# A change to a kernel

A Trainium2 kernel in Tile. Each change is traced through the code before it is run; then its result is given, and at the end why.

## The inputs

From the reference program:

~~~python
D_MODEL = 1024
BATCH = 1
SEQ = 512
DEPTH = 1
SG_WIDTH = 512
SG_GROUPS = 8
SG_GROUP_DIM = SG_WIDTH // SG_GROUPS
CHUNK = 128
CV_WIDTH = 512
CV_KERNEL = 31
SB_HEADS = 8
SB_HEAD_DIM = 64
SB_WIDTH = SB_HEADS * SB_HEAD_DIM
Q_BLOCK = 128
N_BRANCH = 3
D_FF = 2816
FFN_KERNEL = 3
IN_COLS = 2 * SG_WIDTH + 2 * CV_WIDTH + 3 * SB_WIDTH + N_BRANCH * D_MODEL
EPS = 1e-6
D_RNN = 1024
N_RNN_BLOCKS = 8
RNN_BLOCK = D_RNN // N_RNN_BLOCKS
CONV_WIDTH = 4
LRU_C = 8.0
HEAD_DIM = 64
N_Q_HEADS = 16
N_KV_HEADS = 4
Q_PER_KV = N_Q_HEADS // N_KV_HEADS
D_ATTN = N_Q_HEADS * HEAD_DIM
D_KV = N_KV_HEADS * HEAD_DIM
WINDOW = 128
BLOCK = 128
ROPE_DIM = HEAD_DIM // 4
ROPE_THETA = 500000.0
NORM_EPS = 1e-6
OFF_RNN_X = 0
OFF_RNN_G = OFF_RNN_X + D_RNN
OFF_Q = OFF_RNN_G + D_RNN
OFF_K = OFF_Q + D_ATTN
OFF_V = OFF_K + D_KV
OFF_ATTN_G = OFF_V + D_KV
OFF_MERGE_R = OFF_ATTN_G + D_ATTN
OFF_MERGE_A = OFF_MERGE_R + D_MODEL
D_IN = OFF_MERGE_A + D_MODEL
_drawn_inputs = setup_inputs
def setup_inputs(seed=0):
    out = dict(first_inputs(seed))
    for name, value in second_inputs(seed + 1).items():
        if name != "x":
            out[name + "_2"] = value
    return out
def setup_inputs(seed=0):
    import zlib
    import numpy as np
    out = dict(_drawn_inputs(seed))
    spreads = {}
    factors = {'sg_ln_g': 4.952,
     'sg_ln_b': 4.713,
     'cv_ln_g': 2.93,
     'cv_ln_b': 3.515,
     'q_norm_g': 7.554,
     'k_norm_g': 7.9,
     'norm_g_2': 8.0,
     'conv_b_2': 5.558,
     'lru_b_a_2': 42.343,
     'lru_b_x_2': 35.286,
     'attn_sinks_2': 38.72,
     'final_norm_g_2': 8.086}
    for name, (base, spread) in spreads.items():
        noise = np.random.default_rng([zlib.crc32(name.encode()), seed]).standard_normal(out[name].shape)
        drawn = base * np.exp(spread * noise) if base else spread * noise
        out[name] = __import__('jax').numpy.asarray(drawn.astype(out[name].dtype))
    for name, factor in factors.items():
        out[name] = (out[name] * factor).astype(out[name].dtype)
    return out
~~~

## The kernel

This version passes the check below.

~~~python
from contextlib import ExitStack
import concourse.bass as bass
import concourse.tile as tile
from concourse import mybir
from concourse._compat import with_exitstack
from concourse.masks import make_identity
F32 = mybir.dt.float32
F32R = mybir.dt.float32r
BF16 = mybir.dt.bfloat16
AF = mybir.ActivationFunctionType
ALU = mybir.AluOpType
P = 128
T = 512
D = 1024
KT = D // P
NT = T // P
NFF = 22
EPS = 1e-6
NEG = -1e30
CONV_LATE = 1200
URGENT = 300
CH = 8
C_U, C_V, C_P, C_G = 0, 512, 1024, 1536
C_Q, C_K, C_VV, C_GATE = 2048, 2560, 3072, 3584
B_U, B_GR, B_Q, B_K, B_V, B_GA, B_MR, B_MA = 0, 1024, 2048, 3072, 3328, 3584, 4608, 5632
def _tile_cols(base, m):
    return list(range(base + m * P, base + (m + 1) * P))
def _head_perm(base, m):
    kvp, j = divmod(m, 4)
    h0, h1 = (2 * kvp) * 4 + j, (2 * kvp + 1) * 4 + j
    return [base + h0 * 64 + e for e in range(64)] + [base + h1 * 64 + e for e in range(64)]
def weight_plan():
    plan = []
    def rows(k):
        return list(range(k * P, (k + 1) * P))
    def add(name, ks, cols):
        for k in ks:
            plan.append((name, rows(k), cols))
    K8, K4 = range(8), range(4)
    for base in (C_V, C_VV):
        for k in K8:
            for m in range(4):
                add("w_in", [k], _tile_cols(base, m))
    for m in range(4):
        add("w_in", K8, _tile_cols(C_G, m))
        add("w_in", K8, _tile_cols(C_P, m))
    for base in (C_U, C_Q, C_K):
        for m in range(4):
            add("w_in", K8, _tile_cols(base, m))
    for br, nm in enumerate(("w_a_out", "w_b_out")):
        for m in range(8):
            add("w_in", K8, _tile_cols(C_GATE + br * D, m))
            add(nm, K4, _tile_cols(0, m))
        for m in range(8 if br == 0 else 0):
            add("w_in", K8, _tile_cols(C_GATE + 2 * D, m))
    for m in range(8):
        add("w_c_out", K4, _tile_cols(0, m))
    for m in range(8):
        add("w_out", K8, _tile_cols(0, m))
    for m in range(NFF):
        add("w_up", K8, _tile_cols(0, m))
        add("w_up", K8, _tile_cols(0, m + NFF))
    for m in range(8):
        add("w_down", range(NFF), _tile_cols(0, m))
    for k in K8:
        for m in range(2):
            add("w_in_2", [k], _tile_cols(B_V, m))
    for m in range(2):
        add("w_in_2", K8, _tile_cols(B_K, m))
    for base in (B_Q, B_GA):
        for m in range(8):
            add("w_in_2", K8, _head_perm(base, m))
    for m in range(9):
        if m < 8:
            add("w_in_2", K8, _tile_cols(B_U, m))
            add("w_in_2", K8, _tile_cols(B_GR, m))
        if m > 0:
            plan.append(("lru_w_a_2", m - 1, None))
            plan.append(("lru_w_x_2", m - 1, None))
    for m in range(8):
        add("w_in_2", K8, _tile_cols(B_MR, m))
        add("w_rnn_out_2", K8, _tile_cols(0, m))
    for m in range(8):
        add("w_in_2", K8, _tile_cols(B_MA, m))
        for k in K8:
            plan.append(("w_attn_out_2", _head_perm(0, k), _tile_cols(0, m)))
    for m in range(8):
        add("w_o_2", K8, _tile_cols(0, m))
    return plan
N_CHUNK = len(weight_plan()) // CH
_PRM = [
    ("ln1_g", 8), ("b_gate", 24), ("cv_w", 124), ("cv_b", 4), ("cv_ln_g", 4), ("cv_ln_b", 4),
    ("q_norm_g", 1), ("k_norm_g", 1), ("ln2_g", 8), ("ffn_conv_w", 132), ("ffn_conv_b", 44),
    ("norm_g_2", 8), ("conv_w_2", 32), ("conv_b_2", 8), ("lru_b_a_2", 8), ("lru_b_x_2", 8),
    ("lru_lambda_2", 8), ("final_norm_g_2", 8),
]
PO, _n = {}, 0
for _k, _c in _PRM:
    PO[_k] = _n
    _n += _c
N_PRM = _n
@with_exitstack
def tile_hybrid_two_block(ctx, tc, xT, wts, prm_d, row_d, sgw_d, rope_d, sink_d, out):
    nc = tc.nc
    V, A, G, PE = nc.vector, nc.scalar, nc.gpsimd, nc.tensor
    const = ctx.enter_context(tc.tile_pool(name="const", bufs=1))
    wp = ctx.enter_context(tc.tile_pool(name="wp", bufs=3))
    pm = ctx.enter_context(tc.tile_pool(name="pm", bufs=4, space=bass.MemoryType.PSUM))
    cnt = [0]
    def nm(s):
        cnt[0] += 1
        return f"{s}{cnt[0]}"
    def bank(tag="mm"):
        return pm.tile([P, 512], F32, tag=tag, name=nm(tag))
    raw, conv = {}, {}
    def w_load(c):
        if c < N_CHUNK and c not in raw:
            raw[c] = wp.tile([P, CH * P], F32, tag="raw", bufs=2, name=f"raw{c}")
            if c == 0:
                for q in (slice(0, 512), slice(512, 1024)):
                    nc.sync.dma_start(out=raw[c][:, q], in_=wts[c][:, q])
            else:
                nc.sync.dma_start(out=raw[c], in_=wts[c])
    def w_split(c):
        if c < N_CHUNK and c not in conv:
            w_load(c)
            if c < N_CHUNK - 5:
                h = wp.tile([P, CH * P], F32R, tag="wh", name=f"wh{c}")
                l = wp.tile([P, CH * P], F32R, tag="wl", name=f"wl{c}")
            else:
                g = grp()
                h, l = (g[:, q : q + 2].rearrange("p a b -> p (a b)") for q in (0, 2))
            step = 512 if c == 0 else CH * P
            for o in range(0, CH * P, step):
                A.copy(out=h[:, o : o + step], in_=raw[c][:, o : o + step])
                V.tensor_tensor(
                    out=l[:, o : o + step], in0=raw[c][:, o : o + step],
                    in1=h[:, o : o + step].bitcast(F32), op=ALU.subtract,
                )
            conv[c] = (h, l)
    wpos = [0]
    def take(n, width=P):
        res = []
        for _ in range(n * P // width):
            c, o = divmod(wpos[0], CH)
            if o == 0 or not res:
                for cc in range(c, c + 3):
                    w_split(cc)
                for cc in range(c, c + 5):
                    w_load(cc)
            h, l = conv[c]
            res.append((h[:, o * P : o * P + width], l[:, o * P : o * P + width]))
            wpos[0] += width // P
        return res
    lanes, clk = {"a": [], "b": []}, {"t": 0, "credit": 0.0, "rate": 1.0, "a": 2, "b": 1}
    def add_bg(gen, lane="a"):
        task = [gen, 0, lane]
        lanes[lane].append(task)
        return task
    def step(task):
        cost, delay = next(task[0], (0, None))
        if delay is None:
            lanes[task[2]].remove(task)
        else:
            task[1] = clk["t"] + delay
        clk["credit"] -= cost
    def tick():
        clk["t"] += 1
        clk["credit"] = min(clk["credit"] + clk["rate"], 2 * clk["rate"] + 1)
        while clk["credit"] > 0:
            todo = [x for k in lanes for x in lanes[k][: clk[k]] if x[1] <= clk["t"]]
            if not todo:
                break
            step(todo[0])
    def finish(*tasks):
        for task in tasks:
            while task in lanes[task[2]]:
                step(task)
    spool = ctx.enter_context(tc.tile_pool(name="sums", bufs=1))
    dp = ctx.enter_context(tc.tile_pool(name="dram", bufs=1, space=bass.MemoryType.DRAM))
    spill = [dp.tile([P, T], F32, name=f"spill{m}") for m in range(KT)]
    prm = const.tile([P, N_PRM], F32, name="prm")
    n0 = PO["b_gate"]
    A.dma_start(out=prm[:, 0:n0], in_=prm_d[:, 0:n0])
    onesD = const.tile([P, P], F32, name="onesD")
    V.memset(onesD, 1.0 / D)
    onesDr = const.tile([P, P], F32R, name="onesDr")
    V.tensor_copy(out=onesDr, in_=onesD)
    ident = const.tile([P, P], F32, name="ident")
    make_identity(nc, ident)
    identB = const.tile([P, P], BF16, name="identB")
    V.tensor_copy(out=identB, in_=ident)
    zero = const.tile([P, 1], F32, name="zero")
    V.memset(zero, 0.0)
    eps = const.tile([P, 8], F32, name="eps")
    for i in range(8):
        V.memset(eps[:, i : i + 1], (i + 1) * EPS)
    gp = ctx.enter_context(tc.tile_pool(name="gp", bufs=14))
    def grp(dt=F32R):
        return gp.tile([P, 4, T], dt, tag="g", name=nm("g"))
    class Area:
        def __init__(self, name, **bufs):
            self.es = ExitStack()
            self.pool = self.es.enter_context(tc.tile_pool(name=name, bufs=1, reuse_waits="tile"))
            self.bufs = bufs
        def tile(self, shape, dt=F32, tag="t"):
            return self.pool.tile(shape, dt, tag=tag, bufs=self.bufs[tag], name=nm(tag))
        def tmp(self, dt=F32):
            return self.tile([P, T], dt)
        def close(self):
            self.es.close()
    area = [None]
    def tmp(dt=F32):
        return area[0].tmp(dt)
    def urgent():
        return tc.high_priority(offset=URGENT)
    def pr(name, i=0):
        return prm[:, PO[name] + i : PO[name] + i + 1]
    def split(src, h, l, eng="a"):
        if eng == "a":
            A.copy(out=h, in_=src)
        else:
            V.tensor_copy(out=h, in_=src)
        V.tensor_tensor(out=l, in0=src, in1=h.bitcast(F32), op=ALU.subtract)
    def mm3(ps, l, r, start, stop):
        (lh, ll), (rh, rl) = l, r
        PE.matmul(ps, lhsT=lh, rhs=rh, start=start, stop=False)
        PE.matmul(ps, lhsT=lh, rhs=rl, start=False, stop=False)
        PE.matmul(ps, lhsT=ll, rhs=rh, start=False, stop=stop)
    def project(acts, n=None, tag="mm"):
        n = n or len(acts)
        ps = bank(tag)
        w = take(n)
        for k in range(n):
            mm3(ps, w[k], acts[k], k == 0, k == n - 1)
            if k % 4 == 3:
                tick()
        return ps
    def split_eps(src, h, l, times=1):
        A.activation(h, src, AF.Identity, bias=eps[:, times - 1 : times])
        V.scalar_tensor_tensor(
            out=l, in0=src, scalar=times * EPS, in1=h.bitcast(F32), op0=ALU.add, op1=ALU.subtract
        )
    def rsqrt(y, v, scale=1.0, tag="t"):
        A.activation(y, v, AF.Abs_reciprocal_sqrt, scale=scale)
        t = area[0].tile([P, v.shape[-1]], F32, tag)[0 : v.shape[0]]
        V.scalar_tensor_tensor(out=t, in0=y, scalar=-0.5 * scale, in1=y, op0=ALU.mult, op1=ALU.mult)
        V.tensor_tensor(out=t, in0=t, in1=v, op=ALU.mult)
        V.scalar_tensor_tensor(out=y, in0=t, scalar=1.5, in1=y, op0=ALU.add, op1=ALU.mult)
    def mean_sq(S, tok=False, tag="aux", times=8):
        n = S.shape[-1]
        sh, sl = tmp(F32R)[:, 0:n], tmp(F32R)[:, 0:n]
        if times:
            split_eps(S, sh, sl, times)
        else:
            split(S, sh, sl)
        ps = bank(tag)[:, 0:n]
        PE.matmul(ps, lhsT=onesDr, rhs=sh, start=True, stop=False)
        PE.matmul(ps, lhsT=onesDr, rhs=sl, start=False, stop=True)
        if not tok:
            return ps, None
        pt = bank(tag)
        for i in range(NT):
            c = slice(i * P, (i + 1) * P)
            PE.matmul(pt[:, 2 * i : 2 * i + 2], lhsT=sh[:, c], rhs=onesDr[:, 0:2], start=True, stop=False)
            PE.matmul(pt[:, 2 * i : 2 * i + 2], lhsT=sl[:, c], rhs=onesDr[:, 0:2], start=False, stop=True)
        return ps, pt
    def rms_r(ps):
        y = tmp()[:, 0 : ps.shape[-1]]
        rsqrt(y, ps)
        return y
    def rms_tok(pt):
        y = area[0].tile([P, 2 * NT], F32, "s")
        rsqrt(y, pt[:, 0 : 2 * NT], tag="s")
        return y
    def scaled_parts(x, g, h, l):
        A.activation(h, x, AF.Identity, scale=g)
        V.scalar_tensor_tensor(
            out=l, in0=x, scalar=g, in1=h.bitcast(F32), op0=ALU.mult, op1=ALU.subtract
        )
    def pieces(hs, ls):
        return [(hs[k // 4][:, k % 4], ls[k // 4][:, k % 4]) for k in range(4 * len(hs))]
    def split_all(srcs):
        res = pieces([grp() for _ in srcs], [grp() for _ in srcs])
        for k, (h, l) in enumerate(res):
            split(srcs[k // 4][:, k % 4], h, l)
        return res
    def accumulate_sq(S, x, first):
        if first:
            A.activation(S, x, AF.Square)
        else:
            sq = tmp()[:, 0 : x.shape[-1]]
            A.activation(sq, x, AF.Square)
            V.tensor_tensor(out=S, in0=S, in1=sq, op=ALU.add)
    area[0] = Area("b1", t=12, s=6, qk=2, B=3, stat=1, sel=1, selb=1, mneg=1, zeros=1)
    warm = tmp(BF16)
    V.memset(warm, 0.0)
    ps = bank("aux")
    for _ in range(12):
        PE.matmul(ps, lhsT=warm[:, 0:P], rhs=warm, start=True, stop=True)
    xs = [grp(F32), grp(F32)]
    for k in range(KT):
        nc.sync.dma_start(out=xs[k // 4][:, k % 4], in_=xT[k])
        if k < 2:
            w_load(k)
    nc.sync.dma_start(out=prm[:, n0:], in_=prm_d[:, n0:])
    xs = [xs[k // 4][:, k % 4] for k in range(KT)]
    xgH, xgL = [grp(), grp()], [grp(), grp()]
    xg = pieces(xgH, xgL)
    S = tmp()
    hH, hL = [grp(), grp()], [grp(), grp()]
    hh = pieces(hH, hL)
    vv = grp(F32)
    rt = {}
    def normed():
        ps, pt = mean_sq(S, tok=True)
        rt["tok"] = rms_tok(pt)
        R0 = rms_r(ps)
        for j in range(KT):
            hf = tmp()
            V.scalar_tensor_tensor(
                out=hf, in0=xs[j], scalar=pr("ln1_g", j), in1=R0, op0=ALU.mult, op1=ALU.mult
            )
            split(hf, *hh[j])
    for k in range(2):
        scaled_parts(xs[k], pr("ln1_g", k), *xg[k])
        accumulate_sq(S, xs[k], k == 0)
    pvs = []
    for which in range(2):
        pv = [bank(("mm", "aux")[which]) for _ in range(NT)]
        pvs.append(pv)
        for k in range(KT):
            (w,) = take(4, 512)
            for t in range(NT):
                c = slice(t * P, (t + 1) * P)
                mm3(pv[t], (xg[k][0][:, c], xg[k][1][:, c]), w, k == 0, k == KT - 1)
            if which == 0 and k + 2 < KT:
                scaled_parts(xs[k + 2], pr("ln1_g", k + 2), *xg[k + 2])
                accumulate_sq(S, xs[k + 2], False)
            if which == 0 and k == KT - 1:
                normed()
    sgw = grp(F32)[:, 0:2].rearrange("p a b -> p (a b)")
    nc.sync.dma_start(out=sgw, in_=sgw_d)
    row = grp(F32)[:, 0:3].rearrange("p a b -> p (a b)")
    nc.sync.dma_start(out=row, in_=row_d)
    st = area[0].tile([P, 4 * NT], F32, "stat")
    vs = grp(F32)
    for t in range(NT):
        A.activation(
            vs[:, t], pvs[0][t], AF.Gelu_apprx_tanh, scale=rt["tok"][:, 2 * t : 2 * t + 1],
            accum_out=st[:, t : t + 1],
        )
    for t in range(NT):
        r = rt["tok"][:, 2 * t : 2 * t + 1]
        A.activation(vv[:, t], pvs[1][t], AF.Identity, scale=r)
    def sg_norm():
        for g in range(8):
            c = slice(g * P, (g + 1) * P)
            G.affine_select(
                out=sgw[:, c], in_=sgw[:, c], compare_op=ALU.is_ge, fill=0.0, base=0,
                pattern=[[1, P]], channel_multiplier=-1,
            )
        V.tensor_scalar(out=st[:, 0:NT], in0=st[:, 0:NT], scalar1=1.0 / 512, scalar2=None, op0=ALU.mult)
        for t in range(NT):
            v = vs[:, t]
            V.tensor_scalar(out=v, in0=v, scalar1=st[:, t : t + 1], scalar2=None, op0=ALU.subtract)
            sq = tmp()
            A.activation(sq, v, AF.Square, accum_out=st[:, NT + t : NT + t + 1])
            yield 0.4, 0
        rs = st[:, 2 * NT : 3 * NT]
        V.tensor_scalar(
            out=st[:, NT : 2 * NT], in0=st[:, NT : 2 * NT], scalar1=1.0 / 512, scalar2=EPS, op0=ALU.mult, op1=ALU.add
        )
        rsqrt(rs, st[:, NT : 2 * NT], tag="s")
        yield 0.5, 0
        for t in range(NT):
            v = vs[:, t]
            V.scalar_tensor_tensor(
                out=v, in0=v, scalar=rs[:, t : t + 1], in1=row[:, 0:T], op0=ALU.mult, op1=ALU.mult
            )
            V.tensor_tensor(out=v, in0=v, in1=row[:, T : 2 * T], op=ALU.add)
            yield 1.3, 0
    norm_task = add_bg(sg_norm())
    cin, acc = grp(F32), grp(F32)
    def conv31(i):
        c, a = cin[:, i], acc[:, i]
        A.activation(a, c, AF.Identity, scale=pr("cv_w", 30 * 4 + i), bias=pr("cv_b", i))
        with tc.high_priority(offset=-CONV_LATE):
            for d in range(1, 31):
                V.scalar_tensor_tensor(
                    out=a[:, d:T], in0=c[:, 0 : T - d], scalar=pr("cv_w", (30 - d) * 4 + i), in1=a[:, d:T],
                    op0=ALU.mult, op1=ALU.add,
                )
    clk.update(rate=1.6)
    for i in range(4):
        ps = project(hh)
        sg = tmp()
        A.activation(sg, ps, AF.Sigmoid)
        ps = project(hh)
        V.tensor_tensor(out=cin[:, i], in0=sg, in1=ps, op=ALU.mult)
        conv31(i)
    us = grp(F32)
    for m in range(4):
        ps = project(hh)
        A.activation(us[:, m], ps, AF.Gelu_apprx_tanh)
    finish(norm_task)
    ya4 = grp(F32)
    def sg_mix():
        for m in range(4):
            ps = bank("aux")
            for c in range(NT):
                for e in range(2):
                    g = 2 * m + e
                    PE.matmul(
                        ps[e * 64 : e * 64 + 64, c * P : (c + 1) * P], lhsT=vs[:, c, g * 64 : g * 64 + 64],
                        rhs=sgw[:, g * P : (g + 1) * P], start=True, stop=True,
                    )
            ya = ya4[:, m].rearrange("p (c t) -> p c t", c=NT)
            bs = row[:, 2 * T + m * P : 2 * T + (m + 1) * P].unsqueeze(1).to_broadcast([P, NT, P])
            V.tensor_tensor(out=ya, in0=ps.rearrange("p (c t) -> p c t", c=NT), in1=bs, op=ALU.add)
            V.tensor_tensor(out=ya4[:, m], in0=ya4[:, m], in1=us[:, m], op=ALU.mult)
            yield 1.3, 1
    mix_task = add_bg(sg_mix())
    selD = tmp()
    V.memset(selD, 0.0)
    for j in range(4):
        V.memset(selD[0:64, 10 * j : 10 * j + 1], 1.0 / 64)
        V.memset(selD[64:128, 10 * j + 1 : 10 * j + 2], 1.0 / 64)
    sel = area[0].tile([P, 32], F32R, "sel")
    V.tensor_copy(out=sel, in_=selD[:, 0:32])
    selB = area[0].tile([64, 4, P], F32R, "selb")
    zeros = area[0].tile([P, T], F32, "zeros")
    V.memset(zeros, 0.0)
    selBf = tmp()
    V.memset(selBf, 0.0)
    for base in (0, 32):
        blk = selBf[base : base + 8]
        V.memset(blk, 1.0)
        blk = blk.rearrange("p (a b) -> p a b", a=4)
        G.affine_select(
            out=blk, in_=blk, compare_op=ALU.is_ge, fill=0.0, base=0, pattern=[[P, 4], [1, P]],
            channel_multiplier=-64,
        )
        G.affine_select(
            out=blk, in_=blk, compare_op=ALU.is_ge, fill=0.0, base=63, pattern=[[-P, 4], [-1, P]],
            channel_multiplier=64,
        )
    V.tensor_copy(out=selB, in_=selBf[0:64].rearrange("p (a b) -> p a b", a=4))
    mneg = tmp()
    V.memset(mneg[:, 0:P], NEG)
    G.affine_select(
        out=mneg[:, 0:P], in_=mneg[:, 0:P], compare_op=ALU.is_ge, fill=0.0, base=0,
        pattern=[[1, P]], channel_multiplier=-1,
    )
    mnegB = area[0].tile([P, P], BF16, "mneg")
    V.tensor_copy(out=mnegB, in_=mneg[:, 0:P])
    def qk_norm(f, gname, scale):
        parts = []
        for j in range(4):
            sq = tmp()
            A.activation(sq, f[:, j], AF.Square)
            sh, sl = tmp(F32R), tmp(F32R)
            split_eps(sq, sh, sl)
            parts.append((sh, sl))
            yield 0.6, 0
            if j % 2 == 1:
                yield 0, 2
                if j == 1:
                    pss = bank("aux")
                for i in (j - 1, j):
                    s8 = sel[:, 8 * i : 8 * i + 8]
                    PE.matmul(pss[0:8], lhsT=s8, rhs=parts[i][0], start=i == 0, stop=False)
                    PE.matmul(pss[0:8], lhsT=s8, rhs=parts[i][1], start=False, stop=i == 3)
        r2 = tmp(F32R)
        A.copy(out=r2[0:64], in_=zeros[0:64])
        with urgent():
            y = tmp()
            rsqrt(y[0:8], pss[0:8])
            if scale != 1.0:
                V.tensor_scalar(out=y[0:8], in0=y[0:8], scalar1=scale, scalar2=None, op0=ALU.mult)
            A.copy(out=r2[0:8], in_=y[0:8])
            V.tensor_tensor(out=r2[32:40], in0=y[0:8], in1=r2[0:8].bitcast(F32), op=ALU.subtract)
        yield 3.5, 5
        for j in range(4):
            ps = bank("aux")
            PE.matmul(ps, lhsT=selB[:, j], rhs=r2[0:64], start=True, stop=True)
            V.scalar_tensor_tensor(
                out=f[:, j], in0=f[:, j], scalar=pr(gname), in1=ps, op0=ALU.mult, op1=ALU.mult
            )
            yield 0.66, 0
    fq, fk = grp(F32), grp(F32)
    heads, ready = [], []
    def queue_heads():
        yield from qk_norm(fq, "q_norm_g", 0.125)
        while len(ready) < 2:
            yield 0, 1
        yield from qk_norm(fk, "k_norm_g", 1.0)
        heads.extend(add_bg(attention(m)) for m in range(4))
    for f in (fq, fk):
        for m in range(4):
            A.copy(out=f[:, m], in_=project(hh))
        ready.append(f)
        if f is fq:
            qk_task = add_bg(queue_heads())
    def high_low(f, r, o, g):
        A.copy(out=g[r], in_=f[r])
        V.tensor_tensor(out=g[o], in0=f[r], in1=g[r].bitcast(F32), op=ALU.subtract)
    def low_high(g, r, o, g2):
        A.copy(out=g2[o], in_=g[r].bitcast(F32))
        A.copy(out=g2[r], in_=g[o].bitcast(F32))
    yc = []
    offs = [0, 128, 384, 768]
    def attention(m):
        Bs = []
        for hf in range(2):
            r, o = slice(hf * 64, hf * 64 + 64), slice(64 - hf * 64, 128 - hf * 64)
            g = area[0].tile([P, 3, T], F32R, "qk")
            high_low(fq[:, m], r, o, g[:, 0])
            high_low(fk[:, m], r, o, g[:, 1])
            low_high(g[:, 1], r, o, g[:, 2])
            yield 1.2, 2 if m == 0 else 1
            Bt = area[0].tile([P, 1280], F32, "B")
            Bs.append(Bt)
            for i in (3, 2, 1, 0):
                cx = (i + 1) * P
                qs = slice(i * P, cx)
                ps = bank("aux")
                PE.matmul(ps[:, 0:cx], lhsT=g[:, 0, qs], rhs=g[:, 1, 0:cx], start=True, stop=False)
                PE.matmul(ps[:, 0:cx], lhsT=g[:, 0, qs], rhs=g[:, 2, 0:cx], start=False, stop=False)
                PE.matmul(ps[:, qs], lhsT=identB, rhs=mnegB, start=False, stop=True)
                F, R = tmp(), tmp()
                Bi = Bt[:, offs[i] : offs[i] + cx]
                A.activation(F[:, 0:cx], ps[:, 0:cx], AF.Sigmoid, scale=-1.0)
                A.activation(Bi, ps[:, 0:cx], AF.Sigmoid)
                V.tensor_tensor_scan(
                    out=R[:, 0:cx][:, ::-1], data0=F[:, 0:cx][:, ::-1], data1=zero.to_broadcast([P, cx]),
                    initial=1.0, op0=ALU.mult, op1=ALU.add,
                )
                V.tensor_tensor(out=Bi[:, 0 : cx - 1], in0=Bi[:, 0 : cx - 1], in1=R[:, 1:cx], op=ALU.mult)
                yield 0.2 + 0.27 * (i + 1), 0 if i else 1
        po = bank("aux")
        parts = {}
        def transposed(j):
            n = (NT - j) * P
            for e in range(2):
                ps = bank("aux")
                for i in range(j, NT):
                    PE.transpose(
                        ps[:, (i - j) * P : (i - j + 1) * P],
                        Bs[e][:, offs[i] + j * P : offs[i] + (j + 1) * P], ident,
                    )
                parts[j, e] = tmp()[:, 0:n]
                if e == 0:
                    A.copy(out=parts[j, e], in_=ps[:, 0:n])
                else:
                    V.tensor_copy(out=parts[j, e], in_=ps[:, 0:n])
        def weighted(j):
            for e in range(2):
                PE.matmul(
                    po[e * 64 : e * 64 + 64, j * P : T], lhsT=vv[:, j, m * P + e * 64 : m * P + e * 64 + 64],
                    rhs=parts[j, e], start=j == 0, stop=j == NT - 1,
                )
        for j in range(NT):
            transposed(j)
            yield 0.1 + 0.13 * (NT - j), 1
            if j > 0:
                weighted(j - 1)
        weighted(NT - 1)
        if not yc:
            yc.append(grp(F32))
        A.copy(out=yc[0][:, m], in_=po)
        yield 0, 0
    def cv_norm():
        def mean2(tiles, times):
            s = tmp()
            V.tensor_tensor(out=s, in0=tiles[0], in1=tiles[1], op=ALU.add)
            V.tensor_tensor(out=s, in0=s, in1=tiles[2], op=ALU.add)
            V.tensor_tensor(out=s, in0=s, in1=tiles[3], op=ALU.add)
            return mean_sq(s, times=times)[0]
        ts = [acc[:, i] for i in range(4)]
        ps = mean2(ts, 0)
        yield 2.4, 0
        for i in range(4):
            V.scalar_tensor_tensor(out=ts[i], in0=ps, scalar=-2.0, in1=ts[i], op0=ALU.mult, op1=ALU.add)
        sqs = []
        for i in range(4):
            sqs.append(tmp())
            A.activation(sqs[i], ts[i], AF.Square)
        yield 2.4, 0
        ps = mean2(sqs, 4)
        r = tmp()
        rsqrt(r, ps, 2.0)
        yield 4.8, 0
        for i in range(4):
            V.tensor_tensor(out=ts[i], in0=ts[i], in1=r, op=ALU.mult)
            sg = tmp()
            A.activation(sg, ts[i], AF.Sigmoid, scale=pr("cv_ln_g", i), bias=pr("cv_ln_b", i))
            V.tensor_scalar(
                out=ts[i], in0=ts[i], scalar1=pr("cv_ln_g", i), scalar2=pr("cv_ln_b", i),
                op0=ALU.mult, op1=ALU.add,
            )
            V.tensor_tensor(out=ts[i], in0=ts[i], in1=sg, op=ALU.mult)
            yield 1.6, 0
    finish(mix_task)
    mg = [grp(F32), grp(F32)]
    mg = [mg[m // 4][:, m % 4] for m in range(KT)]
    clk.update(rate=1.7)
    def gate(m, br, sg):
        A.activation(sg, project(hh), AF.Sigmoid, bias=pr("b_gate", br * 8 + m))
        return sg
    for br, y in enumerate((ya4, acc)):
        if br == 1:
            finish(cv_task)
        ys = split_all([y])
        for m in range(KT):
            sg = gate(m, br, tmp())
            ps = project(ys)
            if br == 0:
                V.tensor_tensor(out=mg[m], in0=sg, in1=ps, op=ALU.mult)
            else:
                V.tensor_tensor(out=sg, in0=sg, in1=ps, op=ALU.mult)
                V.tensor_tensor(out=mg[m], in0=mg[m], in1=sg, op=ALU.add)
        if br == 0:
            cv_task = add_bg(cv_norm(), "b")
            sgs = [grp(F32), grp(F32)]
            sgs = [gate(m, 2, sgs[m // 4][:, m % 4]) for m in range(KT)]
    finish(qk_task)
    finish(*heads)
    ys = split_all(yc)
    mgs = pieces([grp(), grp()], [grp(), grp()])
    for m in range(KT):
        ps = project(ys)
        V.tensor_tensor(out=sgs[m], in0=sgs[m], in1=ps, op=ALU.mult)
        V.tensor_tensor(out=mg[m], in0=mg[m], in1=sgs[m], op=ALU.add)
        split(mg[m], *mgs[m])
    area[0].close()
    area[0] = Area("ffn", t=12, s=6, g=3)
    def residual(ps, res, x, g, parts, S, m, scale=None):
        V.tensor_tensor(out=x, in0=ps, in1=res, op=ALU.add)
        scaled_parts(x, g, *parts)
        accumulate_sq(S, x, m == 0)
    X = [grp(F32), grp(F32)]
    X = [X[m // 4][:, m % 4] for m in range(KT)]
    xg = pieces([grp(), grp()], [grp(), grp()])
    S = tmp()
    xres = []
    for m in range(KT):
        x = tmp()
        nc.sync.dma_start(out=x, in_=xT[m])
        ps = project(mgs)
        residual(ps, x, X[m], pr("ln2_g", m), xg[m], S, m)
    with urgent():
        R1 = rms_r(mean_sq(S)[0])
    h2 = pieces([grp(), grp()], [grp(), grp()])
    def norm2():
        for k in range(KT):
            hf = tmp()
            V.scalar_tensor_tensor(
                out=hf, in0=X[k], scalar=pr("ln2_g", k), in1=R1, op0=ALU.mult, op1=ALU.mult
            )
            split(hf, *h2[k])
            yield 1.3, 0
    norm_task = add_bg(norm2())
    clk.update(rate=0.7)
    EARLY = 3
    ffs = []
    def up_conv(m, early):
        y, a = project(xg if early else h2), tmp()
        if early:
            ps, y = y, tmp()
            V.tensor_tensor(out=y, in0=ps, in1=R1, op=ALU.mult)
        A.activation(a, y, AF.Identity, scale=pr("ffn_conv_w", 88 + m), bias=pr("ffn_conv_b", m))
        for d in (1, 2):
            V.scalar_tensor_tensor(
                out=a[:, d:T], in0=y[:, 0 : T - d], scalar=pr("ffn_conv_w", (2 - d) * 44 + m), in1=a[:, d:T],
                op0=ALU.mult, op1=ALU.add,
            )
        return a
    cur = []
    for m in range(NFF):
        if m == EARLY:
            finish(norm_task)
        a = up_conv(m, m < EARLY)
        A.activation(a, a, AF.Silu)
        b = up_conv(m + NFF, m < EARLY)
        V.tensor_tensor(out=a, in0=a, in1=b, op=ALU.mult)
        if not cur:
            ng = len(ffs) // 2
            cur = [area[0].tile([P, 4, T], F32R, "g") if ng < 3 else grp()]
            cur = [cur[0][:, q] for q in range(4)]
        h, l = cur.pop(0), cur.pop(0)
        split(a, h, l)
        ffs.append((h, l))
    xg3 = pieces([grp(), grp()], [grp(), grp()])
    S = spool.tile([P, T], F32, name="S2")
    for m in range(KT):
        ps = project(ffs)
        residual(ps, X[m], X[m], pr("norm_g_2", m), xg3[m], S, m)
        nc.sync.dma_start(out=spill[m], in_=X[m])
    area[0].close()
    area[0] = Area("b2", t=10, s=24, v=1, p=4, u=6, rope=2, mask=1, sink=1, s8=3)
    VV = area[0].tile([P, NT, 256], F32, "v")
    pv = [bank("aux") for _ in range(NT)]
    for k in range(KT):
        (w,) = take(2, 256)
        for t in range(NT):
            c = slice(t * P, (t + 1) * P)
            mm3(pv[t][:, 0:256], (xg3[k][0][:, c], xg3[k][1][:, c]), w, k == 0, k == KT - 1)
    cos, sin = area[0].tile([P, T], F32, "rope"), area[0].tile([P, T], F32, "rope")
    nc.sync.dma_start(out=cos, in_=rope_d[0])
    nc.sync.dma_start(out=sin, in_=rope_d[1])
    sink = area[0].tile([P, 16], F32, "sink")
    nc.sync.dma_start(out=sink, in_=sink_d)
    mask = area[0].tile([P, 2 * P], F32, "mask")
    V.memset(mask, 0.0)
    G.affine_select(
        out=mask[:, 0:P], in_=mask[:, 0:P], compare_op=ALU.is_gt, fill=8 * NEG, base=0,
        pattern=[[1, P]], channel_multiplier=-1,
    )
    G.affine_select(
        out=mask[:, P : 2 * P], in_=mask[:, P : 2 * P], compare_op=ALU.is_ge, fill=8 * NEG, base=0,
        pattern=[[-1, P]], channel_multiplier=1,
    )
    with urgent():
        ps, pt = mean_sq(S, tok=True, tag="mm")
        R2 = rms_r(ps)
        rtok = rms_tok(pt)
        V.tensor_tensor(out=cos, in0=cos, in1=R2, op=ALU.mult)
        V.tensor_tensor(out=sin, in0=sin, in1=R2, op=ALU.mult)
    lam = prm[:, PO["lru_lambda_2"] : PO["lru_lambda_2"] + 8]
    sp4, hb = area[0].tile([P, 8], F32, "s8"), area[0].tile([P, 16], F32, "s8")
    def softplus():
        def s8():
            return area[0].tile([P, 8], F32, "s")
        ab, e, z, w, q = s8(), s8(), s8(), s8(), s8()
        V.tensor_scalar(out=ab, in0=lam, scalar1=-1.0, scalar2=None, op0=ALU.mult)
        V.tensor_tensor(out=ab, in0=ab, in1=lam, op=ALU.min)
        A.activation(e, ab, AF.Exp)
        V.tensor_scalar(out=z, in0=e, scalar1=2.0, scalar2=None, op0=ALU.add)
        V.reciprocal(out=z, in_=z)
        V.tensor_tensor(out=z, in0=z, in1=e, op=ALU.mult)
        V.tensor_tensor(out=w, in0=z, in1=z, op=ALU.mult)
        V.tensor_scalar(out=q, in0=w, scalar1=1.0 / 19, scalar2=1.0 / 17, op0=ALU.mult, op1=ALU.add)
        for d in (15, 13, 11, 9, 7, 5, 3, 1):
            V.tensor_tensor(out=q, in0=q, in1=w, op=ALU.mult)
            V.tensor_scalar(out=q, in0=q, scalar1=1.0 / d, scalar2=None, op0=ALU.add)
        V.tensor_tensor(out=q, in0=q, in1=z, op=ALU.mult)
        V.tensor_scalar(out=q, in0=q, scalar1=8.0, scalar2=None, op0=ALU.mult)
        V.tensor_scalar(out=sp4, in0=lam, scalar1=-4.0, scalar2=0.0, op0=ALU.mult, op1=ALU.max)
        V.tensor_tensor(out=sp4, in0=sp4, in1=q, op=ALU.add)
        V.tensor_scalar(
            out=hb, in0=prm[:, PO["lru_b_a_2"] : PO["lru_b_a_2"] + 16], scalar1=0.5, scalar2=None, op0=ALU.mult
        )
    softplus()
    h3 = pieces([grp(), grp()], [grp(), grp()])
    def norm3():
        for k in range(KT):
            hf = tmp()
            V.scalar_tensor_tensor(
                out=hf, in0=X[k], scalar=pr("norm_g_2", k), in1=R2, op0=ALU.mult, op1=ALU.mult
            )
            split(hf, *h3[k])
            yield 1.3, 0
    norm_task = add_bg(norm3())
    clk.update(rate=0.5)
    def rope(ps):
        f, sh = tmp(), tmp()
        V.stream_shuffle(sh, ps, [i + 8 if i < 8 else i - 8 if i < 16 else i for i in range(32)])
        V.tensor_tensor(out=f, in0=ps, in1=cos, op=ALU.mult)
        V.tensor_tensor(out=sh, in0=sh, in1=sin, op=ALU.mult)
        V.tensor_tensor(out=f, in0=f, in1=sh, op=ALU.add)
        return f
    for t in range(NT):
        A.activation(VV[:, t], pv[t][:, 0:256], AF.Identity, scale=rtok[:, 2 * t : 2 * t + 1])
    lo, hi = slice(0, 64), slice(64, 128)
    KS = [grp(), grp()]
    for kvp in range(2):
        f = rope(project(xg3))
        for e, (r, o) in enumerate(((lo, hi), (hi, lo))):
            high_low(f, r, o, KS[kvp][:, 2 * e])
            low_high(KS[kvp][:, 2 * e], r, o, KS[kvp][:, 2 * e + 1])
    ya = []
    def window_attention(kvp, n):
        nk = P if n == 0 else 2 * P
        qs = slice(n * P, (n + 1) * P)
        ks = slice((n + 1) * P - nk, (n + 1) * P)
        prs = []
        for e in range(2):
            kv = 2 * kvp + e
            pr4 = area[0].tile([P, 4, 256], F32, "p")
            prs.append(pr4)
            m4, nm4, es, sm = (area[0].tile([P, 4], F32, "s") for _ in range(4))
            for jp in range(2):
                ps = bank("aux")
                for d in range(2):
                    j = 2 * jp + d
                    z = ps[:, d * 256 : d * 256 + nk]
                    q = QS[kv][:, j, qs]
                    PE.matmul(z, lhsT=q, rhs=KS[kvp][:, 2 * e, ks], start=True, stop=False)
                    PE.matmul(z, lhsT=q, rhs=KS[kvp][:, 2 * e + 1, ks], start=False, stop=True)
                    V.tensor_tensor_reduce(
                        out=pr4[:, j, 0:nk], in0=z, in1=mask[:, 2 * P - nk : 2 * P], op0=ALU.add, op1=ALU.max,
                        scale=0.125, scalar=sink[:, kv * 4 + j : kv * 4 + j + 1], accum_out=m4[:, j : j + 1],
                    )
                yield 0.85, 0
            V.tensor_scalar(out=nm4, in0=m4, scalar1=-1.0, scalar2=None, op0=ALU.mult)
            V.tensor_tensor(out=es, in0=sink[:, kv * 4 : kv * 4 + 4], in1=m4, op=ALU.subtract)
            A.activation(es, es, AF.Exp)
            for j in range(4):
                A.activation(
                    pr4[:, j, 0:nk], pr4[:, j, 0:nk], AF.Exp, bias=nm4[:, j : j + 1], accum_out=sm[:, j : j + 1]
                )
            yield 0.2, 1
            V.tensor_tensor(out=sm, in0=sm, in1=es, op=ALU.add)
            V.reciprocal(out=sm, in_=sm)
            for j in range(4):
                V.tensor_scalar(
                    out=pr4[:, j, 0:nk], in0=pr4[:, j, 0:nk], scalar1=sm[:, j : j + 1], scalar2=None, op0=ALU.mult
                )
            yield 1.2, e
        po = bank("aux")
        parts = {}
        def transposed(kb):
            for e in range(2):
                ps = bank("aux")
                for j in range(4):
                    PE.transpose(ps[:, j * P : (j + 1) * P], prs[e][:, j, kb * P : (kb + 1) * P], ident)
                parts[kb, e] = tmp()
                if e == 0:
                    A.copy(out=parts[kb, e], in_=ps)
                else:
                    V.tensor_copy(out=parts[kb, e], in_=ps)
        def weighted(kb):
            blk = n - nk // P + 1 + kb
            for e in range(2):
                f = kvp * P + e * 64
                PE.matmul(
                    po[e * 64 : e * 64 + 64], lhsT=VV[:, blk, f : f + 64], rhs=parts[kb, e], start=kb == 0,
                    stop=kb == nk // P - 1,
                )
        for kb in range(nk // P):
            transposed(kb)
            yield 0.6, 1
            if kb > 0:
                weighted(kb - 1)
        weighted(nk // P - 1)
        y = ya[kvp][:, :, qs]
        V.scalar_tensor_tensor(
            out=y, in0=po.rearrange("p (a b) -> p a b", a=4), scalar=0.5, in1=y, op0=ALU.mult, op1=ALU.mult
        )
        yield 0.66, 0
    def silu2(ps, out):
        t = tmp()
        A.activation(t, ps, AF.Tanh, scale=0.5)
        V.scalar_tensor_tensor(out=out, in0=t, scalar=1.0, in1=ps, op0=ALU.add, op1=ALU.mult)
    QS = [grp() for _ in range(4)]
    for kvp in range(2):
        for j in range(4):
            f = rope(project(xg3))
            high_low(f, lo, hi, QS[2 * kvp][:, j])
            high_low(f, hi, lo, QS[2 * kvp + 1][:, j])
    finish(norm_task)
    clk.update(rate=1.5)
    units = []
    for kvp in range(2):
        ya.append(grp(F32))
        for j in range(4):
            silu2(project(h3), ya[kvp][:, j])
        units += [add_bg(window_attention(kvp, n)) for n in range(NT)]
    yr = [grp(F32), grp(F32)]
    def lru(m, u, uh, ul):
        ps, pi = project([(uh, ul)]), project([(uh, ul)])
        t, i, v = tmp(), tmp(), tmp()
        A.activation(t, ps, AF.Tanh, scale=0.5, bias=hb[:, m : m + 1])
        A.activation(i, pi, AF.Tanh, scale=0.5, bias=hb[:, 8 + m : 9 + m])
        V.tensor_scalar(out=t, in0=t, scalar1=1.0, scalar2=sp4[:, m : m + 1], op0=ALU.add, op1=ALU.mult)
        a = tmp()
        A.activation(a, t, AF.Exp, scale=-1.0)
        A.activation(t, t, AF.Tanh)
        V.tensor_tensor(out=v, in0=a, in1=a, op=ALU.mult)
        V.scalar_tensor_tensor(out=v, in0=v, scalar=1.0, in1=t, op0=ALU.add, op1=ALU.mult)
        A.activation(v, v, AF.Sqrt, scale=1.0 / 16)
        V.scalar_tensor_tensor(out=i, in0=i, scalar=1.0, in1=u, op0=ALU.add, op1=ALU.mult)
        V.tensor_tensor(out=v, in0=v, in1=i, op=ALU.mult)
        V.tensor_tensor_scan(out=a, data0=a, data1=v, initial=0.0, op0=ALU.mult, op1=ALU.add)
        y = yr[m // 4][:, m % 4]
        V.tensor_tensor(out=y, in0=y, in1=a, op=ALU.mult)
    late = None
    clk.update(rate=0.5)
    for m in range(9):
        if m < 8:
            ps = project(h3)
            u = area[0].tile([P, T], F32, "u")
            A.activation(u, ps, AF.Identity, scale=pr("conv_w_2", 24 + m), bias=pr("conv_b_2", m))
            for d in (1, 2, 3):
                V.scalar_tensor_tensor(
                    out=u[:, d:T], in0=ps[:, 0 : T - d], scalar=pr("conv_w_2", (3 - d) * 8 + m), in1=u[:, d:T],
                    op0=ALU.mult, op1=ALU.add,
                )
            uh, ul = area[0].tile([P, T], F32R, "u"), area[0].tile([P, T], F32R, "u")
            split(u, uh, ul)
            silu2(project(h3), yr[m // 4][:, m % 4])
        if late:
            lru(*late)
        late = (m, u, uh, ul)
    clk.update(rate=1.5)
    mg = [grp(F32), grp(F32)]
    mg = [mg[m // 4][:, m % 4] for m in range(KT)]
    for br in range(2):
        if br == 1:
            finish(*units)
        ys = split_all(yr if br == 0 else ya)
        if br == 1:
            mgs = pieces([grp(), grp()], [grp(), grp()])
        for m in range(KT):
            t = tmp()
            A.activation(t, project(h3), AF.Tanh, scale=0.5)
            ps = project(ys)
            if br == 0:
                V.scalar_tensor_tensor(out=mg[m], in0=t, scalar=1.0, in1=ps, op0=ALU.add, op1=ALU.mult)
            else:
                V.scalar_tensor_tensor(out=t, in0=t, scalar=1.0, in1=ps, op0=ALU.add, op1=ALU.mult)
                V.tensor_tensor(out=mg[m], in0=mg[m], in1=t, op=ALU.add)
                split(mg[m], *mgs[m])
    X = [grp(F32), grp(F32)]
    for m in range(KT):
        nc.sync.dma_start(out=X[m // 4][:, m % 4], in_=spill[m])
    ws = [take(KT) for _ in range(KT)]
    for c in (slice(0, T // 2), slice(T // 2, T)):
        S = tmp()[:, c]
        for m in range(KT):
            ps = bank()[:, c]
            for k in range(KT):
                mm3(ps, ws[m][k], (mgs[k][0][:, c], mgs[k][1][:, c]), k == 0, k == KT - 1)
            x = X[m // 4][:, m % 4, c]
            V.scalar_tensor_tensor(out=x, in0=ps, scalar=0.5, in1=x, op0=ALU.mult, op1=ALU.add)
            if m < KT - 1:
                accumulate_sq(S, x, m == 0)
            else:
                sq = tmp()[:, c]
                A.activation(sq, x, AF.Square)
            V.tensor_scalar(out=x, in0=x, scalar1=pr("final_norm_g_2", m), scalar2=None, op0=ALU.mult)
            if m == KT - 2:
                sh, sl = tmp(F32R)[:, c], tmp(F32R)[:, c]
                split_eps(S, sh, sl, 8)
        ps = bank("aux")[:, c]
        PE.matmul(ps, lhsT=onesDr, rhs=sh, start=True, stop=False)
        PE.matmul(ps, lhsT=onesDr, rhs=sl, start=False, stop=False)
        PE.matmul(ps, lhsT=onesD, rhs=sq, start=False, stop=True)
        with urgent():
            R3 = rms_r(ps)
        for m in range(0, KT, 2):
            y = area[0].tile([P, 2, T // 2], F32)
            x = X[m // 4][:, m % 4 : m % 4 + 2, c]
            V.tensor_tensor(out=y, in0=x, in1=R3.unsqueeze(1).to_broadcast([P, 2, T // 2]), op=ALU.mult)
            (nc.sync if m % 4 else A).dma_start(out=out[m : m + 2, :, c].rearrange("a p t -> p a t"), in_=y)
    area[0].close()
    assert wpos[0] == CH * N_CHUNK
def _pack(inp):
    import numpy as np
    f32 = np.float32
    a = {k: np.asarray(v) for k, v in inp.items()}
    w = np.empty((N_CHUNK, P, CH, P), f32)
    for i, (name, r, c) in enumerate(weight_plan()):
        src = a[name][0]
        w[i // CH, :, i % CH] = src[r] if c is None else src[r[0] : r[-1] + 1, c[0] : c[-1] + 1] if (
            r[-1] - r[0] == P - 1 and c[-1] - c[0] == P - 1
        ) else src[np.ix_(r, c)]
    cols = []
    for name, n in _PRM:
        v = a[name].reshape(-1)
        v = np.concatenate([v, v]) if v.size == 64 else v
        cols.append(v.reshape(n, P).T)
    def wide(v):
        return np.broadcast_to(v.reshape(1, -1), (P, v.size))
    sgb = np.repeat(a["sg_b"][0].reshape(4, 2, P), 64, axis=1).transpose(1, 0, 2).reshape(P, 4 * P)
    row = np.concatenate([wide(a["sg_ln_g"]), wide(a["sg_ln_b"]), sgb], axis=1)
    pos = np.arange(T, dtype=f32)
    inv = f32(500000.0) ** (-np.arange(0, 16, 2, dtype=f32) / f32(16))
    ang = (pos[:, None] * inv[None, :]).astype(f32)
    co, si = np.cos(ang).T.astype(f32), np.sin(ang).T.astype(f32)
    cos, sin = np.ones((P, T), f32), np.zeros((P, T), f32)
    for b in (0, 64):
        cos[b : b + 8] = cos[b + 8 : b + 16] = co
        sin[b : b + 8] = -si
        sin[b + 8 : b + 16] = si
    arrays = dict(
        xT=a["x"][0].T.reshape(KT, P, T), wts=w.reshape(N_CHUNK, P, CH * P), prm=np.concatenate(cols, axis=1),
        row=row, sgw=a["sg_w"][0].transpose(2, 0, 1).reshape(P, 8 * P), rope=np.stack([cos, sin]),
        sink=wide(a["attn_sinks_2"]),
    )
    return {k: np.ascontiguousarray(v, dtype=f32) for k, v in arrays.items()}
def kernel(**inputs):
    import concourse.bacc as bacc
    import numpy as np
    from concourse.bass_utils import run_bass_kernel_spmd
    arrays = {f"in_{k}": v for k, v in _pack(inputs).items()}
    nc = bacc.Bacc("TRN2", target_bir_lowering=False, num_devices=1)
    args = {
        k[3:]: nc.dram_tensor(k, v.shape, mybir.dt.from_np(v.dtype), kind="ExternalInput").ap()
        for k, v in arrays.items()
    }
    out = nc.dram_tensor("out", (KT, P, T), F32, kind="ExternalOutput").ap()
    with tile.TileContext(nc) as tc:
        tile_hybrid_two_block(
            tc, args["xT"], args["wts"], args["prm"], args["row"], args["sgw"], args["rope"], args["sink"], out
        )
    r = run_bass_kernel_spmd(nc, [arrays], core_ids=[0])
    got = r.results[0]["out"]
    return np.ascontiguousarray(got.reshape(D, T).T).reshape(1, T, D)
~~~

## The check

Each version is built for the chip and then run in the instruction-level simulator with its race detector on. The run must end, and the outputs must be finite and agree with the reference within bounds. A version can fail by a data race, a semaphore race, a deadlock, NaN or inf, wrong values, a read of memory that it has not written, or a refusal by the build. The simulator fills memory that was never written with NaN and refuses most reads of bytes that still belong to an earlier tile. Tile gives a tile its slot at its first write; tiles of one tag take their slots in the order in which the code first writes them, while other ready work may be reordered; a deadlock over slots is found when the kernel is built. The race detector takes semaphore waits and drains, with what follows from them, as order. Queue order serves between TensorE's matmuls and transposes, except in the row-tile case below; on another engine it does not order a compute instruction's write after an earlier compute instruction's read, whatever the distance. It also counts as data races, when nothing orders them, two engines on one PSUM bank and 32-partition quadrant, reads included; two matmuls from different row tiles of one tiling mode into one bank and quadrant; and two Pool instructions in which different Q7 cores both read or both write the same 16 partitions, the cores being counted from each operand's start partition. A wait on an engine's compute instruction covers its earlier compute instructions. Most reads of SBUF or PSUM bytes last written under another tensor's name are refused, padding included.

## Change 1, to the kernel above

~~~diff
--- before.py
+++ after.py
@@ -518,7 +518,7 @@
             high_low(fq[:, m], r, o, g[:, 0])
             high_low(fk[:, m], r, o, g[:, 1])
             low_high(g[:, 1], r, o, g[:, 2])
-            yield 1.2, 2 if m == 0 else 1
+            yield 1.2, 2 if hf == 0 else 1
             Bt = area[0].tile([P, 1280], F32, "B")
             Bs.append(Bt)
             for i in (3, 2, 1, 0):
~~~

### Trace

1. The single hunk alters the delay yielded in `attention(m)` after `low_high`. It was 2 for both halves of m=0 and 1 otherwise; it becomes 2 for hf=0 and 1 for hf=1, at every m. No instruction, shape or operand changes. What moves is the interleaving of lane "a" tasks with each other and with the main stream, hence the write order in tags "qk" (2), "B" (3), "t" (12), "aux" (4), "g" (14).

2. Emission rules. `tick` steps the first ready task of `lanes["a"][:2]` while credit is positive; credit is capped at 2·1.7+1=4.4. Ticks: `project(hh)` gives 2, `project(ys)` gives 1. The br=0 loop gives 24, the third gates 16, the br=1 loop 24. `finish(*heads)` ignores delays and runs tasks singly. Semaphores come from Tile, so the open question is a slot cycle.

3. Cost of one head: per half 1.2+1.28+1.01+0.74+0.47=4.7, two halves 9.4, tail 0.62+0.49+0.36+0.23=1.7, total 11.1. Four heads cost 44.4, about 26 ticks. Before them come 8 ticks of the fk projections plus 64; `sg_mix` (5.2) and two `qk_norm` (8.5 each, plus delays) use roughly 25. The heads therefore run under `tick`, two at once.

4. Tag "B": a task holds two tiles until `transposed(3)`. Two tasks want four of three slots. Can the fourth `Bt` be written before the older task has traced its last transposes? Its Sigmoid would wait for a slot while the older task still needs its `A.copy(out=parts[j, e]...)`. Steps are named S0/S5 (splits), S1-4/S6-9 (blocks), T0-T3, End.

5. Original order, credit starting full, A=head 0, B=head 1, t relative. t0: A.S0 (ready 2), B.S0, credit 2.0. t1: credit 3.7, B.S1-4 take B slot 1, 0.2. t2: A.S1,S2 take slot 2, −0.39. t3: A.S3,S4, B.S5, −1.1. t4: A.S5 (ready 6), −0.6. t5: credit 1.1, B.S6 takes slot 3, −0.18. t6: A.S6 writes the fourth tile before any transposes. On these numbers the passing code would already overdraw the tag.

6. That disagreement has to be resolved. The starting credit is not full: the last `qk_norm` steps run in the same tick, and `cv_norm` in lane "b" (2.4, 2.4, 4.8, 4×1.6, all delay 0) is added after tick 24 of the br=0 loop and consumes every gap that lane "a" leaves. It also drives credit negative for several ticks, during which delays of 1 or 2 expire. While `cv_norm` is live, B still precedes it in `todo`. So step 5's start is one assumption, corrected here by a low-credit start.

7. Low-credit start, original. t0: A.S0 only. t1: B.S0. t2-3: A.S1-4 (slot 1), then B.S1 fills A's delay (slot 2). A.S5 (delay 2): B advances S2-4, S5. A.S6 takes slot 3, A runs to S9 (delay 1). B.S6 fills that gap if credit remains, again a fourth tile with A's four transposes untraced. Each of A's T steps costs under 0.7 with delay 1, so B.S6 lands among them on nearly any start. The passing build thus survives a fourth tile traced early: Tile's scheduler holds the waiting write and reorders other ready work. Trace order alone does not stall ScalarE; a cycle needs A's later tiles to depend on slots held behind B's stalled work.

8. That cycle, tested. A's transposes need "aux" and "t" tiles written in tag order after B's. B.S6: `ps` (aux) is read by the stalled `Bi` Sigmoid, so it stays held; F and R stay held by the final multiply. If B traces S6-S9 before A.T3, four aux banks plus A's `po` exceed 4: deadlock. With `po` and k stalled banks, A needs k≤2 for one free bank. So k is what matters.

9. Does the change raise k? For the pair (0,1): A.S5 now has delay 1, so A reaches its tail sooner; B.S0 has delay 2, so B lags more. Both lower k. For later pairs, the younger task's S0 is delayed by 2, lowering its lead, and the older is past hf=0 or delayed only at its start; the S5 delay stays 1. A head-2 delay while head 3 has not entered costs nothing. One adverse case: a younger task delayed at S0 lets `cv_norm` or credit accumulation shift phases. The exact tick phase against `cv_norm` and the "g" allocation of `yc` is not fixed by this count.

10. The riskiest access is the fourth `Bt` write with its held aux banks; `todo[0]` priority for the older task and the longer S0 delay keep k from growing. No data race or value change follows, as dataflow is unchanged. A slot deadlock at build is possible, not shown. The forecast is a pass, with real uncertainty.

Verdict before the run: it passes the check (chance of passing: 57 in 100).

### Result

The version passed the check.

## Why change 1 passed

A near version deadlocked:

~~~text
DeadlockException: Deadlock detected!
Tile B197_1978 (needed by I-1986, InstActivation from kernel.py::534) is waiting for a slot of tag 'B' of pool 'b1' (bufs=3); all of that tag's slots are held by B154_1740, B166_1804, B188_1936.
Tile aux211_2051 (needed by I-2052, InstMatmult from kernel.py::528) is waiting for a slot of tag 'aux' of pool 'pm' (bufs=4); all of that tag's slots are held by aux198_1979, aux201_2001, aux204_2011, aux208_2041.
Tile qk282_2384 (needed by I-2385, InstTensorCopy from kernel.py::506) is waiting for a slot of tag 'qk' of pool 'b1' (bufs=2); all of that tag's slots are held by qk186_1915, qk266_2284.
[cut]
~~~

From that version to this one:

~~~diff
--- before.py
+++ after.py
@@ -519,5 +519,5 @@
             high_low(fk[:, m], r, o, g[:, 1])
             low_high(g[:, 1], r, o, g[:, 2])
-            yield 1.2, 3 if m == 0 else 1
+            yield 1.2, 2 if hf == 0 else 1
             Bt = area[0].tile([P, 1280], F32, "B")
             Bs.append(Bt)
~~~

Tag "B" has 3 slots and a live head holds two `Bt` until `transposed(3)`. A fourth `Bt` stalls `A.activation(Bi, ...)`, which pins its "aux" bank. The rule comes from the code and the message: the head holding two tiles must reach `transposed(3)` with at most two stalled banks beside `po` (4 "aux" slots).

Hand count (not run): the heads enter 19 ticks after the fk projections begin, with credit 1.76; call that t0. With `2 if hf == 0 else 1`, head 0 returns after one tick and takes the third "B" slot at t5. Head 1 asks for the fourth at t9 and has two blocks traced when head 0 runs `transposed(3)` at t11, so one bank is free. Later pairs never want a fourth tile.

With `3 if m == 0 else 1`, head 0 sleeps from t5 to t8. Head 1 splits (qk186) and takes the third slot (B188). Head 0 then asks for B197 and, being `todo[0]`, traces all four blocks: aux198, aux201, aux204, aux208. Head 1's third block, aux211, gets no bank, so neither head reaches its transposes and qk186 stays held. The message does not name heads; this assignment comes from the hand count, which reproduces the spacing of the printed names from B154 to aux211. The build found that cycle, so no program resulted.

On a chip. No chip run of this version is shown, and a pass in the simulator leaves that open.

The trace in hindsight. Steps 8 and 9 decided it: k≤2 is the right bound, but k went uncounted.
Step 3, "use roughly 25": `sg_mix` ends during the fq ticks; the heads enter at tick 19.
Step 7, "t0: A.S0 only": credit is 1.76, so both splits run at t0. Step 6 leaned on `cv_norm`, which joins only after t13; both starts were guesses.
Step 9, "Both lower k": k is 2 before and after, the states matching from t8.
Step 8, "F and R stay held by the final multiply": that multiply reads only `Bi` and `R`; `F` is last read by the scan, which does not wait on `Bt`. Step 8 covered only the younger head stalling; the near deadlock is the older head taking the fourth tile, step 5's pattern. The pass settles step 10's deadlock doubt for this build.

To carry over. When a change alters the delays of interleaved trace-time generators that share pool tags, run the tick and credit clock from its true start and see which task takes the last slot. Then count the PSUM banks pinned behind the stalled write against what the releasing task still needs.
